# A change to a kernel

A Trainium2 kernel in raw Bass. Each change is traced through the code before it is run; then its result is given, and at the end why.

## The inputs

From the reference program:

~~~python
D_MODEL = 1024
BATCH = 1
SEQ = 512
DEPTH = 2
HEAD_DIM = 64
N_HEADS_A = D_MODEL // (2 * HEAD_DIM)
N_HEADS_B = D_MODEL // (2 * HEAD_DIM)
N_HEADS_C = D_MODEL // (2 * HEAD_DIM)
A_WIDTH = N_HEADS_A * HEAD_DIM
B_WIDTH = N_HEADS_B * HEAD_DIM
HYB_IN = 3 * A_WIDTH + 3 * B_WIDTH + N_HEADS_B
DIFF_QK = 2 * N_HEADS_C * HEAD_DIM
DIFF_V = N_HEADS_C * 2 * HEAD_DIM
D_FF = 2816
CONV_WIDTH = 3
ROPE_THETA = 10000.0
DILATED_PATTERNS = ((128, 1), (512, 4), (2048, 16))
BLOCK_Q = 128
NORM_EPS = 1e-6
SUBLN_EPS = 1e-5
N_EVEN = (DEPTH + 1) // 2
N_ODD = DEPTH // 2
D_MIX = D_MODEL
W_CONV = D_MIX // 4
W_GLA = D_MIX // 4
W_MLA = D_MIX // 4
W_CFM = D_MIX // 4
SC_WIDTH = 3
GLA_HEADS = 4
GLA_DV = W_GLA // GLA_HEADS
GLA_DK = GLA_DV // 2
GLA_LOWRANK = 16
GLA_TAU = 16.0
GLA_CHUNK = 64
MLA_HEADS = 4
MLA_V_DIM = W_MLA // MLA_HEADS
MLA_NOPE = 64
MLA_ROPE = 32
MLA_Q_RANK = 256
MLA_KV_RANK = 128
ROPE_BASE = 10000.0
Q_BLOCK = 128
CFM_WIDTH = 31
FFN_CONV_WIDTH = 3
def setup_inputs(seed=0):
    out = dict(first_inputs(seed))
    for name, value in second_inputs(seed + 1).items():
        if name != "x":
            out[name + "_2"] = value
    return out
def setup_inputs(seed=0):
    import zlib
    import numpy as np
    out = dict(_drawn_inputs(seed))
    spreads = {}
    factors = {'diff_subln': 3.844,
     'ffn_conv_b': 6.098,
     'b_gla_a_2': 8.0,
     'g_gla_head_2': 8.0,
     'g_mla_q_2': 8.0,
     'g_mla_kv_2': 7.305,
     'g_cfm_ln_2': 8.0,
     'b_cfm_ln_2': 8.0,
     'g_branch_2': 5.26}
    for name, (base, spread) in spreads.items():
        noise = np.random.default_rng([zlib.crc32(name.encode()), seed]).standard_normal(out[name].shape)
        drawn = base * np.exp(spread * noise) if base else spread * noise
        out[name] = __import__('jax').numpy.asarray(drawn.astype(out[name].dtype))
    for name, factor in factors.items():
        out[name] = (out[name] * factor).astype(out[name].dtype)
    return out
~~~

## The kernel

This version passes the check below. Parts that the changes do not touch are left out, as marked.

~~~python
import math
from contextlib import ExitStack
import concourse.bass as bass
from concourse import mybir
import numpy as np
F32 = mybir.dt.float32
F32R = mybir.dt.float32r
I32 = mybir.dt.int32
U8 = mybir.dt.uint8
ALU = mybir.AluOpType
ACT = mybir.ActivationFunctionType
P = 128
T = 512
NB = T // P
D = 1024
KD = D // P
# ... lines 17 to 19 left out
DH = 64
# ... lines 21 to 24 left out
NEG, BIG = -1e30, 3e38
# ... lines 26 to 38 left out
GROUPS = [("hyb_in", B1_IN, W8), ("out0a", KD, KH * P), ("out0b", KD, KH * P), *ffn_groups(0),
          ("diff_in", DIFF_IN, W8), ("out1a", KD, KH * P), ("out1b", KD, KH * P), *ffn_groups(1),
          ("mix_in0", MIX_IN, W8), ("out2a", KD, KH * P), ("out2b", KD, KH * P), *ffn_groups(2),
          ("mix_in1", MIX_IN, W8), ("out3a", KD, KH * P), ("out3b", KD, KH * P), *ffn_groups(3)]
FIRST = {name: sum(t for _, t, _ in GROUPS[:n]) for n, (name, _, _) in enumerate(GROUPS)}
WIDTH = [w for _, t, w in GROUPS for _ in range(t)]
# ... lines 45 to 85 left out
class Index:
    def __init__(self, n, i=None):
        self.n, self.i, self.slot = n, i, n % 2
    def at(self, k):
        return self.n + k if self.i is None else self.n + k + 2 * self.i
    def turn(self, k=0, by=1):
        v = by * (self.n // 2 + k)
        return v if self.i is None else v + by * self.i
    def after(self, k):
        return Index(self.n + k, self.i)
# ... lines 96 to 103 left out
        self.eng, self.sem, self.n, self.i, self.per = eng, sem, 0, None, 0
# ... lines 105 to 145 left out
def allocate(nc, ctx):
    b = Buffers()
    def sb(name, shape, dtype=F32):
        return ctx.enter_context(nc.sbuf_tensor(name, shape, dtype))
# ... lines 150 to 172 left out
    b.acc = sb("acc", [P, T])
# ... lines 174 to 191 left out
    b.n_lo, _ = at(low_at, "n_lo", [P, KD, T], F32R, n)
# ... lines 193 to 200 left out
    b.heads, _ = at(arena_at, "heads", [P, 16, T], F32R)
    b.qk, n = at(arena_at, "qk", [P, 16, T])
    b.v, n = at(arena_at, "v", [P, NB, D], F32, n)
# ... lines 204 to 210 left out
    b.cpad, _ = at(arena_at, "cpad", [P, 2, T + 2 * CPAD], F32, n)
    b.gate_in, _ = at(arena_at, "gate_in", [P, 4, T], F32, mx)
    b.probs2, n = at(arena_at, "probs2", [P, 6, T], F32, mx)
    b.pt2, n = at(arena_at, "pt2", [P, 2, NB, T], F32, n)
    b.scale4, _ = at(arena_at, "scale4", [P, 4, T], F32, n)
    b.decayed, _ = at(arena_at, "decayed", [P, 2, 2, T], F32, M_GG * T)
    b.G, b.X, b.S, b.O = (ctx.enter_context(nc.psum_tensor(f"bank_{x}", [P, 2, T], F32)) for x in "GXSO")
    def sem(name):
        return ctx.enter_context(nc.semaphore(name))
# ... lines 220 to 225 left out
    b.x_squared = sem("x_squared")
# ... lines 227 to 235 left out
    b.dve_order = sem("dve_order")
    b.act_order = sem("act_order")
    b.acc_ready = sem("acc_ready")
# ... lines 239 to 253 left out
    b.moment_squared = sem("moment_squared")
# ... lines 255 to 257 left out
    b.mean_taken = sem("mean_taken")
    b.normed = sem("normed")
    b.nhi_ready = sem("nhi_ready")
    b.nlo_ready = sem("nlo_ready")
# ... lines 262 to 268 left out
    b.posted = sem("posted")
    b.turned = [sem(f"turned{k}") for k in range(2)]
    b.roped = sem("roped")
    b.scored = sem("scored")
    b.masked = sem("masked")
    b.exped = sem("exped")
    b.scaled = sem("scaled")
    b.pt_ready = sem("pt_ready")
# ... lines 277 to 282 stand in the diff
    b.fox_in = sem("fox_in")
    b.fox_rows = nc.dram_tensor("fox_rows", (8, T), F32, kind="Internal").ap()
    b.lam = sem("lam")
    b.sub_sq = sem("sub_sq")
    b.sub_rs = sem("sub_rs")
    b.sub_tmp = sem("sub_tmp")
    b.angle = sem("angle")
    b.rope2 = sem("rope2")
# ... lines 291 to 334 left out
def group_tiles(name):
    return FIRST[name], next(t for n, t, _ in GROUPS if n == name)
# ... lines 337 to 349 left out
EARLY_TILES = 8
# ... lines 351 to 380 left out
def turn_halves(sp, b, a, n):
# ... lines 382 to 389 left out
    elif a.n:
        sp.wait_ge(b.sum_done, 3)
    else:
        sp.wait_ge(b.acc_ready, 1)
# ... lines 394 to 397 left out
def load_inputs(sp, b, a, names, weights):
    done = EARLY_TILES if a.n == 0 else 0
    for m in range(done, len(a.tiles) + TURN_LAG):
# ... lines 401 to 405 left out
def load_group(sp, b, name, weights, done=0):
    g0, tiles = group_tiles(name)
    width = WIDTH[g0]
    if name.startswith("out"):
        for m in range(done, tiles):
            load_tile(sp, b, Index(g0 + m), weights, m, width)
        return
    for i, g, g_next in pairs(sp, g0 + done, tiles - done):
        load_tile(sp, b, g, weights, 2 * i + done, width)
        load_tile(sp, b, g_next, weights, 2 * i + done + 1, width)
    if (tiles - done) % 2:
        load_tile(sp, b, Index(g0 + tiles - 1), weights, tiles - 1, width)
def split_lo(pool, b, g, width):
    pool.wait_ge(b.hi_ready, g.at(1))
    wait(pool, b.gemm_done, place_free(g))
    w = columns_of(g, width)
    pool.tensor_tensor(b.wlo[:, g.slot, w], b.raw[:, g.slot, w], b.whi[:, g.slot, w], ALU.subtract).then_inc(b.lo_ready, 1)
def split_lo_dve(dve, b, g):
# ... lines 424 to 429 stand in the diff
        return
    if name == "up1a":
        pool.wait_ge(b.lo_ready, g0)
# ... lines 433 to 443 stand in the diff
        done = 3
        pool.wait_ge(b.shifted, 8 * RAMPS.index(name) + 8)
        for m in range(2):
            split_lo(pool, b, Index(g0 + m), width)
        ramp_lo(pool, b, name)
    for i, g, g_next in pairs(pool, g0 + done, tiles - done):
        split_lo(pool, b, g, width)
        split_lo(pool, b, g_next, width)
    if (tiles - done) % 2:
        split_lo(pool, b, Index(g0 + tiles - 1), width)
# ... lines 454 to 456 left out
def ramp_lo(pool, b, name):
# ... lines 458 to 461 left out
    pool.wait_ge(b.nlo_ready, NORMS[n].nhi + KD)
# ... lines 463 to 475 left out
def split_hi(act, b, g, width=None):
# ... lines 477 to 479 left out
        width = WIDTH[g.n]
# ... lines 481 to 484 left out
def take(act, b, g, dst, scale=1.0, lead=True, width=None, ramp=False):
    act.wait_ge(b.gemm_done, g.at(1))
    act.activation(dst, b.G[:, g.slot, :], ACT.Copy, scale=scale).then_inc(b.evacuated, 1)
    if ramp:
        ramp_second_hi(act, b, g.after(2))
    elif lead:
        split_hi(act, b, g.after(2), width)
def take_scaled(dve, b, g, dst, scale=1.0):
    dve.wait_ge(b.gemm_done, g.at(1))
    dve.scalar_tensor_tensor(dst, b.G[:, g.slot, :], float(scale), b.rstd[:, :], ALU.mult, ALU.mult).then_inc(b.evacuated, 1)
def gemm(pe, b, g, hi, lo, pieces, ready=None, part=None, hi_at=0, lo_at=0, half=False, start=True):
# ... lines 496 to 498 left out
    out, at = b.G[:, g.slot, :], place(g.n)
    for k in part or range(pieces):
# ... lines 501 to 505 left out
        mm = pe.matmul(out, b.wlo[:, g.slot, w], hi[:, hi_at + k, :], start=False, stop=(k == pieces - 1))
    if half:
        mm.then_inc(b.half_free, 1)
    if part is None or part[-1] == pieces - 1:
        mm.then_inc(b.gemm_done, 1)
def gemm_n(pe, b, g):
    gemm(pe, b, g, b.n_hi, b.n_lo, KD)
def first_gemms_n(pe, b, g0, nlo, q=None):
    def ready(k):
        if q is not None and k == KH:
            norm_sum(pe, b, q)
        pe.wait_ge(b.nlo_ready, nlo + k + 1)
    gemm(pe, b, Index(g0), b.n_hi, b.n_lo, KD, ready)
    gemm_n(pe, b, Index(g0 + 1))
def ramp_slice_pe(pe, b, g, k, ready):
# ... lines 521 to 523 left out
    out, w = b.G[:, g.slot, :], slice(k * P, (k + 1) * P)
# ... lines 525 to 527 left out
    pe.wait_ge(b.nlo_ready, ready)
    mm = pe.matmul(out, b.whi[:, g.slot, w], b.n_lo[:, k, :], start=False, stop=(k == KD - 1))
    if k == KH - 1:
        mm.then_inc(b.half_free, 1)
    if k == KD - 1:
        mm.then_inc(b.gemm_done, 1)
def ramp_gemms_n(pe, b, name, nlo):
    g0 = FIRST[name]
# ... lines 536 to 544 left out
    gemm(pe, b, g, b.n_hi, b.n_lo, KD, None, range(KH), start=False)
# ... lines 546 to 548 left out
def norm_sum(pe, b, q):
    pe.wait_ge(b.acc_ready, q + 1)
    if q == 0:
        pe.matmul(b.S[:, 0, :], b.k["ones"], b.acc[:, :], start=True, stop=True).then_inc(b.sum_done, 1)
    else:
        pe.matmul(b.S[:, 0, :], b.k["ones"], b.acc[:, :], start=True, stop=False)
        pe.wait_ge(b.last_ready, q)
        pe.matmul(b.S[:, 0, :], b.k["ones"], b.sq[:, 0, :], start=False, stop=True).then_inc(b.sum_done, 1)
def rms_scale_act(act, b, link, q):
    exp_and_ln(act)
    act.wait_ge(b.sum_done, q + 1)
    link(act.activation(b.rstd[:, :], b.S[:, 0, :], ACT.Ln, bias=b.eps1, scale=1.0 / D))
    act.activation(b.rstd[:, :], b.rstd[:, :], ACT.Exp, scale=-0.5).then_inc(b.rstd_ready, 1)
def exp_and_ln(act):
    act.preload_act_table_set("natural_log_exp_and_others")
def gained_hi_act(act, b, gain, k):
    act.activation(b.n_hi[:, k, :], b.h[:, k, :], ACT.Copy, scale=v_(b, gain, k)).then_inc(b.nhi_ready, 1)
def gained_lo_dve(dve, b, gain, nhi, k):
    dve.wait_ge(b.nhi_ready, nhi + k + 1)
    dve.scalar_tensor_tensor(b.n_lo[:, k, :], b.h[:, k, :], v_(b, gain, k), b.n_hi[:, k, :], ALU.mult,
                             ALU.subtract).then_inc(b.nlo_ready, 1)
# ... lines 570 to 573 left out
        self.n, self.g0, self.gain, self.bias, self.nhi, self.split = n, FIRST[group], gain, bias, nhi, split
# ... lines 575 to 577 left out
        self.before = (n // 2 + n % 2) * len(WIDE_ADDS) + n // 2 * len(NARROW_ADDS)
# ... lines 579 to 593 left out
def norm_tile_pe(pe, b, x, m):
    def first(src, start=False):
        return pe.matmul(b.O[:, 0, :], b.k["ones"], src, start=start, stop=False)
    def second(src, start=False):
        return pe.matmul(b.S[:, 1, :], b.k["ones"], src, start=start, stop=False)
    if m == 2:
        pe.wait_ge(b.part_ready, x.n + 1)
        pe.matmul(b.S[:, 0, :], b.k["ones"], b.acc[:, :], start=True, stop=True).then_inc(b.part_summed, 1)
    if x.narrow and m == 6:
        pe.wait_ge(b.shift_summed, x.added("q1"))
        first(b.acc[:, :], True)
# ... lines 605 to 607 left out
    if x.plain:
        pe.wait_ge(b.plain_summed, 6)
        pe.matmul(b.O[:, 1, :], b.k["ones"], b.mixed[:, 1], start=True, stop=False)
# ... lines 611 to 620 left out
    else:
        pe.wait_ge(b.shift_summed, x.added("q6"))
        first(b.acc[:, :], True)
        second(b.mixed[:, 0], True)
    if x.plain:
        pe.wait_ge(b.plain_squared, KD)
        pe.matmul(b.O[:, 1, :], b.k["ones"], b.rstd[:, :], start=False, stop=True)
    pe.wait_ge(b.shifted, 8 * x.n + 8)
    pe.matmul(b.O[:, 0, :], b.k["ones"], b.h[:, 7, :], start=False, stop=True).then_inc(b.first_moment, 1)
# ... lines 630 to 635 left out
def norm_tile_act(act, b, x, m):
    for ahead in x.splits(m):
        split_hi(act, b, Index(x.g0 + ahead))
    if x.plain:
# ... lines 640 to 642 left out
        act.activation(b.mixed[:, 1] if m == 0 else b.rstd[:, :], b.h[:, m, :], ACT.Square).then_inc(b.plain_squared, 1)
        act.activation(b.h[:, m, :], b.h[:, m, :], ACT.Copy, scale=v_(b, "final_norm", m)).then_inc(b.gained, 1)
    if m == 2:
        act.wait_ge(b.part_summed, x.n + 1)
        act.activation(b.mean[:, :], b.S[:, 0, :], ACT.Copy, scale=1.0 / (2 * P)).then_inc(b.shift_ready, 1)
    if m == KD - 1:
        exp_and_ln(act)
    for k in x.shifts.get(m, ()):
# ... lines 651 to 654 left out
        act.activation(square_at(b, x, k), b.h[:, k, :], ACT.Square).then_inc(b.shift_squared, 1)
CENTRED = 2
def normed_bank(b, k):
    return (b.X[:, 0, :], b.X[:, 1, :], b.O[:, 1, :], b.S[:, 1, :])[k % 4]
def norm_centre_pool(pool, b, x):
    pool.wait_ge(b.mean_taken, x.n + 1)
    for k in range(CENTRED, KD):
        h = b.h[:, k, :]
        pool.wait_ge(b.shift_squared, 8 * x.n + k + 1)
        pool.tensor_tensor(h, h, b.mean[:, :], ALU.subtract).then_inc(b.centred, 1)
# ... lines 665 to 672 stand in the diff
    act.activation(b.S[:, 0, :], b.rstd[:, :], ACT.Exp, scale=-0.5).then_inc(b.scale_ready, 1)
    def biased(k):
        if x.split:
            act.wait_ge(b.nlo_ready, x.nhi + k + 1)
        act.activation(b.h[:, k, :], normed_bank(b, k), ACT.Identity, bias=v_(b, x.bias, k)).then_inc(b.h_ready, 1)
    for k in range(KD):
        act.wait_ge(b.normed, 8 * n + k + 1)
        if x.split:
# ... lines 681 to 689 left out
def norm_tile_dve(dve, b, x, m):
    n, h = x.n, [b.h[:, k, :] for k in range(KD)]
    def add(dst, one, two, name, before=None, shifted=0, squared=0):
# ... lines 693 to 701 left out
    if m == 1:
# ... lines 703 to 705 left out
        dve.tensor_tensor(b.acc[:, :], h[0], h[1], ALU.add).then_inc(b.part_ready, 1)
# ... lines 707 to 717 left out
    acc, total = b.acc[:, :], b.mixed[:, 0]
    if x.narrow and m == 4:
        add(acc, h[2], h[3], "d3", shifted=4)
# ... lines 721 to 726 left out
    if not x.narrow and m == 3:
        add(acc, h[2], h[3], "d3", shifted=4)
# ... lines 729 to 732 left out
    if not x.narrow and m == 5:
        add(acc, acc, h[4], "d4", "d3", shifted=5)
        add(total, total, square_at(b, x, 4), "q4", "q3", squared=5)
    if not x.narrow and m == 6:
        add(acc, acc, h[5], "d5", "d4", shifted=6)
        add(acc, acc, h[6], "d6", "d5", shifted=7)
        add(total, total, square_at(b, x, 5), "q5", "q4", squared=6)
        add(total, total, square_at(b, x, 6), "q6", "q5", squared=7)
def norm_end_dve(dve, b, x):
    n, h = x.n, [b.h[:, k, :] for k in range(KD)]
    def low(k):
        dve.wait_ge(b.nhi_ready, x.nhi + k + 1)
        dve.scalar_tensor_tensor(b.n_lo[:, k, :], normed_bank(b, k), v_(b, x.bias, k), b.n_hi[:, k, :], ALU.add,
                                 ALU.subtract).then_inc(b.nlo_ready, 1)
    dve.wait_ge(b.first_moment, n + 1)
    if x.plain:
        dve.tensor_scalar(b.mixed[:, 1], b.O[:, 1, :], EPS2 / D, EPS1 * EPS2, ALU.mult, ALU.add).then_inc(b.plain_summed, 1)
    dve.wait_ge(b.moment_squared, n + 1)
    dve.wait_ge(b.second_moment, n + 1)
    variance = dve.scalar_tensor_tensor(b.rstd[:, :], b.S[:, 1, :], 1.0 / D, b.acc[:, :], ALU.mult, ALU.subtract)
    if x.plain:
        variance.then_inc(b.plain_summed, 1)
# ... lines 755 to 760 stand in the diff
    dve.wait_ge(b.scale_ready, 2 * n + 2)
    for k in range(KD):
        if k < CENTRED:
            dve.wait_ge(b.dve_centred, CENTRED * n + k + 1)
        else:
            dve.wait_ge(b.centred, (KD - CENTRED) * n + k - CENTRED + 1)
        if k >= 4:
# ... lines 768 to 775 left out
    g0, tiles = group_tiles(name)
# ... lines 777 to 782 left out
    g0, tiles = group_tiles(name)
    width = WIDTH[g0]
# ... lines 785 to 798 left out
def products_dve(dve, b, name, alpha):
    g0, tiles = group_tiles(name)
    for i, g, g_next in pairs(dve, g0, tiles):
        for s, x in enumerate((g, g_next)):
            h = b.h[:, bass.ds(2 * i + s, 1), :].rearrange("p a t -> p (a t)")
            dve.wait_ge(b.gemm_done, x.at(1))
            dve.scalar_tensor_tensor(h, h, float(alpha), b.G[:, x.slot, :], ALU.mult, ALU.add).then_inc(b.evacuated, 1)
def squared_products_dve(dve, b, link, name, gain, nhi):
    g0, tiles = group_tiles(name)
    link(dve.memset(b.acc[:, :], 0.0))
    for k in range(tiles):
        if k == tiles - 1:
            dve.sem_inc(b.acc_ready, 1)
# ... lines 812 to 815 left out
        if k == tiles - 1:
            dve.sem_inc(b.last_ready, 1)
        else:
            link(dve.tensor_tensor(b.acc[:, :], b.acc[:, :], b.sq[:, 0, :], ALU.add))
# ... lines 820 to 822 left out
def ffn_up_pe(pe, b, name, nlo, q):
    g0, tiles = group_tiles(name)
    done = 2
    if name in RAMPS:
# ... lines 827 to 829 left out
        done = 4
    else:
        first_gemms_n(pe, b, g0, nlo, q)
    for i, g, g_next in pairs(pe, g0 + done, tiles - done):
# ... lines 834 to 836 left out
    g0, tiles = group_tiles(name)
    scaled = c0 < 2 * FC
    def chunk(g, g_next, c, j, width, width_next, ramp=False, gated=False):
# ... lines 840 to 870 left out
    g0, tiles = group_tiles(name)
# ... lines 872 to 921 left out
def ffn_dve(dve, b, link, f, gain=None, nhi=0, norm=None):
# ... lines 923 to 926 left out
    for half, tag in enumerate("ab"):
# ... lines 928 to 934 left out
        elif half == 0:
            products_dve(dve, b, f"down{f}{tag}", 1.0 if first_block else ALPHA)
        elif norm:
# ... lines 938 to 942 left out
def transpose_pe(pe, b, g, p, src):
    pe.wait_ge(b.evacuated, g.at(1))
    wait(pe, b.x_free[p.slot], p.turn())
    for j in range(NB):
        mm = pe.transpose(b.X[:, p.slot, j * P:(j + 1) * P], src[:, j * P:(j + 1) * P], b.k["ident"])
    mm.then_inc(b.posted, 1)
# ... lines 949 to 955 left out
    dve.tensor_copy(dst, b.X[:, p.slot, :].rearrange("p (j c) -> p j c", j=NB)).then_inc(b.x_free[p.slot], 1)
def rope_dve(dve, b, link, a, r, x, cos, sin):
    s = r % 2
    dve.wait_ge(b.turned[s], 64 * ((a.rope0 + r) // 2 + 1))
    link.mark(dve.tensor_tensor(x, x, cos, ALU.mult))
    link(dve.tensor_tensor(b.sq[:, s, :], b.sq[:, s, :], sin, ALU.mult))
    dve.tensor_tensor(x, x, b.sq[:, s, :], ALU.add).then_inc(b.roped, 1)
def at1(x, n):
# ... lines 964 to 975 stand in the diff
def hyb_in_act(act, b):
    for n in range(1, ATT_HYB.lead):
        split_hi(act, b, Index(ATT_HYB.g0 + n + 2))
def diff_in_act(act, b):
    for n in range(ATT_DIFF.lead):
        split_hi(act, b, Index(ATT_DIFF.g0 + n + 2))
def hyb_in_dve(dve, b, link):
# ... lines 983 to 994 left out
def forget_log_act(act, b, link):
    act.wait_ge(b.fox, 3)
    link(act.activation(forget(b, 3), forget(b, 2), ACT.Exp, scale=-1.0))
# ... lines 998 to 1013 left out
def input_take_dve(dve, b, a, n):
# ... lines 1015 to 1018 left out
    elif kind == "f":
# ... lines 1020 to 1040 left out
def inputs_pe(pe, b, a, step):
    for n, part in a.parts.get(step, ()):
        input_gemm_pe(pe, b, a, n, part)
    for n in follows(a, step):
        input_follow_pe(pe, b, a, n)
# ... lines 1046 to 1069 left out
        step = at // slices
# ... lines 1071 to 1086 left out
def count_posts(a, post, order):
    order = [x for x in order if x[0] != "in" or a.tiles[x[1]][0] == "v"]
    assert len(set(order)) == len(order) and all(kind != "v" for kind, _ in a.tiles[:a.lead - 1])
    a.in_posts = {n: post + order.index(("in", n)) for n, (kind, _) in enumerate(a.tiles) if kind == "v"}
    return order
class Attention:
    def __init__(self, n, heads, branches, causal, per_out, post):
# ... lines 1094 to 1099 left out
        self.steps = self.units + self.lag + 3
# ... lines 1101 to 1131 left out
def attention_pe(pe, b, a, taken, also=lambda step: None):
    for step in range(a.steps):
        u, w, t = step, step - a.lag - 1, step - a.lag
        if u < a.units:
            h, i = a.unit(u)
            for branch in range(a.branches):
                wait(pe, b.masked, max(a.read(u - 3 + a.branches, branch), a.masked0))
                products = a.scores(b, h, i, branch)
                for n, (q, k) in enumerate(products):
                    mm = pe.matmul(a.bank(b, u, branch)[:, 0:a.keys(i)], q, k, start=(n == 0), stop=(n == len(products) - 1))
            mm.then_inc(b.scored, 1)
        if 0 <= w < a.units and w % a.group == a.group - 1:
# ... lines 1144 to 1147 left out
            for j in range(NB):
                first = j * P if a.causal else 0
                for h in heads:
                    mm = pe.matmul(b.O[a.rows(h), (a.out0 + out) % 2, first:T], a.values(b, h, j), a.pt(b, h)[:, j, first:T],
                                   start=(j == 0), stop=(j == NB - 1), skip_group_check=True)
                    if j == NB - 1:
                        mm.then_inc(b.headed, 1)
        if 0 <= t < a.units:
# ... lines 1156 to 1159 left out
            for j in range(a.keys(i) // P):
                mm = pe.transpose(b.X[:, p.slot, j * P:(j + 1) * P], a.probs(b, t)[:, j * P:(j + 1) * P], b.k["ident"])
            mm.then_inc(b.posted, 1)
        also(step)
def attention_act(act, b, a, on_out, also=lambda step: None):
    for step in range(a.steps):
        u, t, w = step, step - a.lag, step - a.lag - 2
        if u < a.units:
            h, i = a.unit(u)
            for branch in range(a.branches):
                act.wait_ge(b.masked, a.read(u, branch))
                x, s = a.probs(b, u, branch)[:, 0:a.keys(i)], a.small(u, branch)
                ins = act.activation(x, x, ACT.Exp, bias=b.nmax[:, s:s + 1], scale=-1.0, accum_out=b.den[:, s:s + 1])
# ... lines 1173 to 1186 left out
def attention_dve(dve, b, a, link, on_out, also=lambda step: None):
    for step in range(a.steps):
# ... lines 1189 to 1196 left out
        for branch in range(a.branches):
            if u < a.units:
# ... lines 1199 to 1204 left out
                dve.tensor_tensor_reduce(out=a.probs(b, u, branch)[:, 0:n], in0=a.bank(b, u, branch)[:, 0:n],
                                         in1=a.mask(b, h, i)[:, 0:n], scale=-1.0, scalar=BIG, op0=ALU.add,
# ... lines 1207 to 1225 left out
DVE_SPLITS = FIRST["diff_in"] + 14
OUT_HYB = Halves(0, (0, KH, 2 * KH, 3 * KH))
OUT_DIFF = Halves(1, (0, KD, KH, KD + KH))
class HybridPairs:
    def __init__(self, post):
        self.n, self.pairs, self.lag, self.buffers, self.group = 0, 8, LAG[0], 3, NB
        self.units = self.pairs * NB
        self.steps = self.units + self.lag + 3
        self.g0 = FIRST["hyb_in"]
        plan_inputs(self, HYB_TILES, 4, 6, 4)
        order = []
        for step in range(self.steps):
# ... lines 1238 to 1258 left out
class DifferentialHeads:
    def __init__(self, post):
        self.n, self.heads, self.lag, self.buffers, self.group = 1, 8, LAG[1], 3, NB
        self.units = self.heads * NB
        self.steps = self.units + self.lag + 3
        self.unit0, self.scaled0, self.masked0, self.head0 = UNITS0[1], SCALED0[1], 64, HEADS0[1]
        self.g0 = FIRST["diff_in"]
        plan_inputs(self, DIFF_TILES, 4, 6, 8)
        order = []
        for step in range(self.steps):
# ... lines 1269 to 1293 left out
def hyb_scores_pe(pe, b, a, u):
# ... lines 1295 to 1298 left out
    for x in range(2):
        q, k = b.qk[a.rows(x), a.tile(o), i * P:(i + 1) * P], b.qk[a.rows(x), a.tile(o) + 4, 0:a.keys(i)]
        mm = pe.matmul(b.S[:, x, 0:a.keys(i)], q, k, start=True, stop=True)
    mm.then_inc(b.scored, 1)
def hyb_values_pe(pe, b, a, o):
# ... lines 1304 to 1306 left out
    if o >= 2:
        pe.wait_ge(b.nlo_ready, 8 + o - 1)
    for j in range(NB):
        for x in range(2):
            h = 2 * o + x
            mm = pe.matmul(b.O[a.rows(x), o % 2, j * P:T], b.v[:, j, h * DH:(h + 1) * DH], b.pt[:, x, j, j * P:T],
                           start=(j == 0), stop=(j == NB - 1), skip_group_check=True)
            if j == NB - 1:
                mm.then_inc(b.headed, 1)
def hyb_transposes_pe(pe, b, a, t):
    o, i = a.unit(t)
    for x in range(2):
# ... lines 1319 to 1321 left out
        for j in range(i + 1):
            mm = pe.transpose(b.X[:, p.slot, j * P:(j + 1) * P], b.probs[:, a.small(t, x), j * P:(j + 1) * P], b.k["ident"])
        mm.then_inc(b.posted, 1)
def hyb_attention_pe(pe, b):
    a = ATT_HYB
    for step in range(a.steps):
        u, w, t = step, step - a.lag - 1, step - a.lag
        if u < a.units:
            hyb_scores_pe(pe, b, a, u)
        if 0 <= w < a.units and w % NB == NB - 1:
# ... lines 1332 to 1342 stand in the diff
         None, x.at[0], x.at[1])
def out_part_pe(pe, b, x, m, part):
    gemm(pe, b, Index(x.b + m), b.heads, b.heads, KH,
         (lambda k: pe.wait_ge(b.nlo_ready, x.nlo + KH + k + 1)) if m == 0 else None, part, x.at[2], x.at[3])
def out_second_pe(pe, b, x):
    for m in range(2):
        out_part_pe(pe, b, x, m, range(KH - 1, KH))
    for m in range(2, KD):
        gemm(pe, b, Index(x.b + m), b.heads, b.heads, KH, None, None, x.at[2], x.at[3])
def hyb_attention_act(act, b, link):
    a, outa = ATT_HYB, FIRST["out0a"]
    for step in range(a.steps):
        u, t, w = step, step - a.lag, step - a.lag - 2
        if u < a.units:
            o, i = a.unit(u)
            for x in range(2):
# ... lines 1359 to 1361 left out
                ins = act.activation(y, y, ACT.Exp, bias=b.nmax[:, n:n + 1], scale=-1.0, accum_out=b.den[:, n:n + 1])
# ... lines 1363 to 1373 left out
        if w >= 0 and w % NB == NB - 1:
            o = w // NB
            act.wait_ge(b.headed, 2 * o + 2)
            act.activation(b.heads[:, a.tile(o), :], b.O[:, o % 2, :], ACT.Copy).then_inc(b.nhi_ready, 1)
# ... lines 1378 to 1391 left out
def out_second_act(act, b, x):
    for m in range(KD):
# ... lines 1394 to 1397 left out
        act.activation(b.sq[:, (m + 1) % 2, :], b.h[:, m, :], ACT.Square).then_inc(b.resid_squared, 1)
def hyb_attention_dve(dve, b, link):
    a, outa = ATT_HYB, FIRST["out0a"]
    for step in range(a.steps):
# ... lines 1402 to 1408 left out
        for x in range(2):
            if u < a.units:
# ... lines 1411 to 1418 left out
                dve.tensor_tensor_reduce(out=b.probs[:, n, 0:keys], in0=b.S[:, x, 0:keys], in1=a.mask(b, o, i, x)[:, 0:keys],
                                         scale=-1.0, scalar=BIG, op0=ALU.add, op1=ALU.min,
# ... lines 1421 to 1426 left out
        if w >= 0 and w % NB == NB - 1:
            o = w // NB
            dve.wait_ge(b.nhi_ready, 8 + o + 1)
            dve.tensor_tensor(b.heads[:, a.tile(o) + 4, :], b.O[:, o % 2, :], b.heads[:, a.tile(o), :],
                              ALU.subtract).then_inc(b.nlo_ready, 1)
# ... lines 1432 to 1445 left out
def residual_dve(dve, b, g, m):
    dve.wait_ge(b.gemm_done, g.n + 1)
    h = b.h[:, m, :]
    dve.tensor_tensor(h, h, b.G[:, g.slot, :], ALU.add).then_inc(b.evacuated, 1)
def out_second_dve(dve, b, link, x):
    link(dve.memset(b.acc[:, :], 0.0))
    for m in range(KD):
# ... lines 1453 to 1456 left out
        if m:
# ... lines 1458 to 1460 left out
            dve.tensor_tensor(b.acc[:, :], b.acc[:, :], b.sq[:, m % 2, :], ALU.add).then_inc(b.resid_summed, 1)
    dve.wait_ge(b.resid_summed, x.sums + KD - 1)
    dve.sem_inc(b.acc_ready, 1)
    gained_lo_dve(dve, b, x.gain, x.gained, KD - 1)
    dve.wait_ge(b.resid_squared, x.squares + KD)
    dve.sem_inc(b.last_ready, 1)
# ... lines 1467 to 1483 left out
def diff_scores_pe(pe, b, a, u):
# ... lines 1485 to 1489 left out
    for x in range(2):
        rows = slice(DH * x, DH * x + DH)
        mm = pe.matmul(b.S[:, x, 0:a.keys(i)], b.qk[rows, h, i * P:(i + 1) * P], b.qk[rows, KD + h, 0:a.keys(i)],
                       start=True, stop=True)
    mm.then_inc(b.scored, 1)
def diff_values_pe(pe, b, a, h):
# ... lines 1496 to 1498 left out
    for j in range(NB):
        mm = pe.matmul(b.O[:, h % 2, j * P:T], b.v[:, j, h * P:(h + 1) * P], b.pt[:, h % 2, j, j * P:T], start=(j == 0),
                       stop=(j == NB - 1), skip_group_check=True)
    mm.then_inc(b.headed, 1)
def diff_transposes_pe(pe, b, a, t):
# ... lines 1504 to 1507 left out
    for j in range(i + 1):
        mm = pe.transpose(b.X[:, p.slot, j * P:(j + 1) * P], b.probs[:, a.small(t, 0), j * P:(j + 1) * P], b.k["ident"])
    mm.then_inc(b.posted, 1)
# ... lines 1511 to 1515 left out
def diff_attention_pe(pe, b):
    a = ATT_DIFF
    for step in range(a.steps):
# ... lines 1519 to 1525 left out
        inputs_pe(pe, b, a, step)
# ... lines 1527 to 1529 left out
        if step == a.steps - 3:
# ... lines 1531 to 1533 left out
        if step == a.steps - 2:
            out_part_pe(pe, b, OUT_DIFF, 1, range(KH - 1))
def diff_attention_act(act, b, link):
    a = ATT_DIFF
    for step in range(a.steps):
        u, t = step, step - a.lag
        if u < a.units:
            h, i = a.unit(u)
            for x in range(2):
# ... lines 1543 to 1545 left out
                ins = act.activation(y, y, ACT.Exp, bias=b.nmax[:, n:n + 1], scale=-1.0, accum_out=b.den[:, n:n + 1])
# ... lines 1547 to 1558 left out
        if a.normed(step) is not None:
            h = a.normed(step)
            act.wait_ge(b.headed, a.head0 + h + 1)
            act.activation(b.mixed[:, h % 2, :], b.O[:, h % 2, :], ACT.Square).then_inc(b.sub_sq, 1)
# ... lines 1563 to 1568 left out
def head_root_act(act, b, link, a, h):
# ... lines 1570 to 1572 left out
    act.activation(b.mean[:, :], b.X[:, p.slot, :], ACT.Ln, bias=b.eps2, scale=1.0 / P).then_inc(b.x_free[p.slot], 1)
    taken_out(act, b, p)
    act.activation(b.mean[:, :], b.mean[:, :], ACT.Exp, scale=-0.5).then_inc(b.sub_rs, 1)
# ... lines 1576 to 1578 left out
def head_scale_dve(dve, b, h):
    dve.wait_ge(b.sub_rs, h + 1)
    if h >= 2:
        dve.wait_ge(b.nlo_ready, OUT_DIFF.nlo + h - 1)
    dve.scalar_tensor_tensor(b.ntmp[:, h % 2, :], b.O[:, h % 2, :], v_(b, "subln"), b.mean[:, :], ALU.mult,
                             ALU.mult).then_inc(b.sub_tmp, 1)
def head_lo_dve(dve, b, h):
    dve.wait_ge(b.nhi_ready, OUT_DIFF.nlo + h + 1)
    dve.tensor_tensor(b.heads[:, KD + h, :], b.ntmp[:, h % 2, :], b.heads[:, h, :], ALU.subtract).then_inc(b.nlo_ready, 1)
def diff_attention_dve(dve, b, link):
    a = ATT_DIFF
    for step in range(a.steps):
# ... lines 1591 to 1667 left out
SCAN_ACT = sum(u[3] == "act" for u in SCAN)
SCAN_DVE = len(SCAN) - SCAN_ACT
# ... lines 1670 to 1681 left out
def scan_scores_pe(pe, b, l, which, part=None):
# ... lines 1683 to 1691 left out
    for first in range(uses[0], uses[-1] + 1, 4):
        part = SCAN[first][2]
        for n in range(first, first + 4):
            if n >= 4:
                who = SCAN[n - 4][3]
                done = l * (SCAN_ACT if who == "act" else SCAN_DVE) + scan_count(n - 3, who)
                pe.wait_ge(b.g_copy_act if who == "act" else b.g_copy_dve, done)
        for j in range(2 if which == FAR[1] else NB):
            for n in range(first, first + 4):
# ... lines 1701 to 1706 left out
                mm = pe.matmul(out[:, j * width:(j + 1) * width], k[rows, s * P:(s + 1) * P], q[rows, t:t + width],
                               start=True, stop=True)
                if j == (1 if which == FAR[1] else NB - 1):
                    mm.then_inc(b.g_score, 1)
def scan_copy_act(act, b, l, which, only=None):
# ... lines 1712 to 1735 left out
def scan_decays_dve(dve, b, link, l, turn):
# ... lines 1737 to 1748 left out
    dve.sem_inc(b.g_diff, 1)
def scan_exp_act(act, b, l, turn):
    act.wait_ge(b.g_diff, l * len(LEVELS) + turn + 1)
    x = decayed(b, turn)
    act.activation(x, x, ACT.Exp, scale=1.0 / GLA_TAU).then_inc(b.g_exp, 1)
def scan_mask_dve(dve, b, l, level):
    for n, (lev, h, _, _) in enumerate(SCAN):
# ... lines 1756 to 1772 left out
def ones_pe(pe, b, p, ones, tiles):
    free_bank(pe, b, p)
    for n, x in enumerate(tiles):
        mm = pe.matmul(b.X[:, p.slot, :], b.k[ones], x, start=(n == 0), stop=(n == len(tiles) - 1))
    mm.then_inc(b.posted, 1)
# ... lines 1778 to 1781 left out
MLA_SCALE = (MLA_NOPE + MLA_ROPE) ** -0.5
# ... lines 1783 to 1789 left out
def mixer_pe(pe, b, l):
    g0 = FIRST[f"mix_in{l}"]
# ... lines 1792 to 1836 left out
    for j in range(NB):
        mm = pe.matmul(latent_values(b)[:, j // 2, j % 2], b.mx[:, M_CKV, j * P:(j + 1) * P], b.ukv[:, 2 * P:],
                       start=True, stop=True)
        if j % 2:
            mm.then_inc(b.latent_v, 1)
    for m in UQ_ORDER:
        p = x_at(l, "UQ", m)
        free_bank(pe, b, p)
        for k in range(2):
            mm = pe.matmul(b.X[:, p.slot, :], b.uq[:, k, m * P:(m + 1) * P], b.mx[:, M_CQ + k, :], start=(k == 0),
                           stop=(k == 1))
        mm.then_inc(b.posted, 1)
# ... lines 1849 to 1852 left out
    for pair in range(2):
        for j in range(NB):
            for h in (2 * pair, 2 * pair + 1):
                rows, at = slice(DH * (h % 2), DH * (h % 2) + DH), (h * NB + j) * T
                mm = pe.matmul(b.O[rows, pair, :], b.mx[:, M_GV + pair, j * P + DH * (h % 2):j * P + DH * (h % 2) + DH],
                               b.scores_t[:, at:at + T], start=(j == 0), stop=(j == NB - 1), skip_group_check=True)
                if j == NB - 1:
                    mm.then_inc(b.g_pv, 1)
# ... lines 1861 to 1899 left out
def mix_out_pe(pe, b, l, half, m, part):
    at = KH * (half == "b")
    gemm(pe, b, Index(FIRST[f"out{2 + l}{half}"] + m), b.n_hi, b.n_lo, KH,
         (lambda k: pe.wait_ge(b.nlo_ready, 56 + 24 * l + at + k + 1)) if m == 0 else None, part, at, at)
# ... lines 1904 to 1907 left out
    g0 = FIRST[f"mix_in{l}"]
# ... lines 1909 to 1920 left out
def mixer_act(act, b, link, l, mixw):
    g0 = FIRST[f"mix_in{l}"]
# ... lines 1923 to 1942 left out
    link(act.activation(x, x, ACT.Exp, scale=-1.0))
# ... lines 1944 to 1956 left out
    for turn, level in enumerate(LEVELS):
# ... lines 1958 to 1965 left out
        if turn == 6:
            act.wait_ge(b.evacuated, g0 + M_CQ + 2)
            for src, dst in ((M_CKV, b.sq[:, 0, :]), (M_CQ, b.sq[:, 1, :]), (M_CQ + 1, b.mixed[:, 0, :])):
                act.activation(dst, b.mx[:, src, :], ACT.Square).then_inc(b.mla_sq, 1)
# ... lines 1970 to 1972 left out
    for d, (dst, n) in enumerate(((b.rstd, P), (b.mean, 2 * P))):
        p = x_at(l, "SUMS", d)
        act.wait_ge(b.posted, p.at(1))
        act.activation(dst[:, :], b.X[:, p.slot, :], ACT.Ln, bias=b.eps2, scale=1.0 / n).then_inc(b.x_free[p.slot], 1)
    for d, dst in enumerate((b.rstd, b.mean)):
        taken_out(act, b, x_at(l, "SUMS", d))
        act.activation(dst[:, :], dst[:, :], ACT.Exp, scale=-0.5).then_inc(b.mla_rs, 1)
# ... lines 1980 to 1985 left out
    for m in UQ_ORDER:
        p = x_at(l, "UQ", m)
        act.wait_ge(b.posted, p.at(1))
        if m < 2:
            act.activation(b.mla_q[0:MLA_NOPE, 2 * m, :], b.X[0:MLA_NOPE, p.slot, :], ACT.Copy, scale=MLA_SCALE)
            act.activation(b.mla_q[0:MLA_NOPE, 2 * m + 1, :], b.X[MLA_NOPE:, p.slot, :], ACT.Copy,
                           scale=MLA_SCALE).then_inc(b.x_free[p.slot], 1)
        else:
            act.activation(b.mx[:, M_CKV, :], b.X[:, p.slot, :], ACT.Copy, scale=MLA_SCALE).then_inc(b.x_free[p.slot], 1)
# ... lines 1995 to 1999 left out
    for j in range(2):
        act.wait_ge(b.g_out, 2 * l + j + 1)
        act.activation(b.mixed[:, j, :], b.mx[:, M_GK + j, :], ACT.Square).then_inc(b.head_sq, 1)
    def also(step):
        if step == LATE_STEPS - 1:
            tile(LATE_TILES)
        if step == 2:
            for j, dst in enumerate((b.rstd, b.mean)):
                p = x_at(l, "HEAD", j)
                act.wait_ge(b.posted, p.at(1))
                act.activation(dst[:, :], b.X[:, p.slot, :], ACT.Ln, bias=b.eps2, scale=1.0 / DH).then_inc(b.x_free[p.slot], 1)
        if step == 3:
            p = x_at(l, "MEAN")
            act.wait_ge(b.posted, p.at(1))
            act.activation(b.acc[:, :], b.X[:, p.slot, :], ACT.Copy, scale=1.0 / (2 * P)).then_inc(b.x_free[p.slot], 1)
            for j, dst in enumerate((b.rstd, b.mean)):
                taken_out(act, b, x_at(l, "HEAD", j))
                act.activation(dst[:, :], dst[:, :], ACT.Exp, scale=-0.5).then_inc(b.head_rs, 1)
        if step == 5:
            act.wait_ge(b.cfm_c, l + 1)
            for j in range(2):
                act.activation(b.mixed[:, j, :], b.mx[:, M_A + j, :], ACT.Square).then_inc(b.cfm_sq, 1)
        if step == 9:
            p = x_at(l, "VAR")
            act.wait_ge(b.posted, p.at(1))
            act.activation(b.acc[:, :], b.X[:, p.slot, :], ACT.Ln, bias=b.eps2, scale=1.0 / (2 * P)).then_inc(b.x_free[p.slot], 1)
        if step == 10:
            taken_out(act, b, x_at(l, "VAR"))
            act.activation(b.acc[:, :], b.acc[:, :], ACT.Exp, scale=-0.5).then_inc(b.cfm_rs, 1)
        if step == 14:
# ... lines 2030 to 2033 left out
            exp_and_ln(act)
# ... lines 2035 to 2043 left out
        if step == ATT_MLA[l].steps - 2:
            branch_squares_act(act, b, l, 3)
        if step == ATT_MLA[l].steps - 1:
# ... lines 2047 to 2056 left out
def branch_squares_act(act, b, l, n):
    number, tile = BRANCHES[n]
    done, count = {0: (b.y_a, l + 1), 1: (b.y_b, 2 * (l + 1)), 3: (b.y_d, 2 * (l + 1)), 2: (b.out_taken, 2 + 2 * l)}[number]
    act.wait_ge(done, count)
    if n:
        act.wait_ge(b.posted, x_at(l, f"BRANCH{n - 1}").at(1))
    for j in range(2):
        act.activation(b.sq[:, j, :], b.mx[:, tile + j, :], ACT.Square).then_inc(b.br_sq, 1)
def branch_take_act(act, b, l, n):
    p = x_at(l, f"BRANCH{n}")
    act.wait_ge(b.posted, p.at(1))
    act.activation(b.scale4[:, n, :], b.X[:, p.slot, :], ACT.Ln, bias=b.eps2, scale=1.0 / (2 * P)).then_inc(b.x_free[p.slot], 1)
def branch_act(act, b, l, n):
    taken_out(act, b, x_at(l, f"BRANCH{n}"))
    act.activation(b.scale4[:, n, :], b.scale4[:, n, :], ACT.Exp, scale=-0.5).then_inc(b.br_rs, 1)
# ... lines 2072 to 2077 left out
def branch_scale_dve(dve, b, l, n):
# ... lines 2079 to 2082 left out
    if n >= 2:
        dve.wait_ge(b.nlo_ready, 56 + 24 * l + 2 * n - 2)
# ... lines 2085 to 2087 left out
def branch_lo_dve(dve, b, l, n):
    for j in range(2):
        k = 2 * n + j
        dve.wait_ge(b.nhi_ready, 56 + 24 * l + k + 1)
        dve.tensor_tensor(b.n_lo[:, k, :], branch_tmp(b, n, j), b.n_hi[:, k, :], ALU.subtract).then_inc(b.nlo_ready, 1)
def mix_residual_dve(dve, b, g, m, alpha):
    dve.wait_ge(b.gemm_done, g.n + 1)
    h = b.h[:, m, :]
    dve.scalar_tensor_tensor(h, h, float(alpha), b.G[:, g.slot, :], ALU.mult, ALU.add).then_inc(b.evacuated, 1)
# ... lines 2097 to 2111 left out
def mixer_dve(dve, b, link, l):
    g0 = FIRST[f"mix_in{l}"]
# ... lines 2114 to 2120 left out
    dve.sem_inc(b.gate_abs, 1)
# ... lines 2122 to 2128 left out
    dve.sem_inc(b.decay_ready, 1)
    for turn in range(4):
        scan_decays_dve(dve, b, link, l, turn)
    def taps(turn):
        first = sum(TAPS[:turn])
        with dve.Fori(0, TAPS[turn]) as i:
            for j in range(2):
                dve.wait_ge(b.conv_tap[j], l * CFM_W + 1 + first + i)
                dve.scalar_tensor_tensor(b.O[:, j, :], b.cpad[:, j, bass.ds(i + (first + 1), T)],
                                         v_(b, f"cfm_dw{l}", 2 * i + (2 * first + 2 + j)), b.O[:, j, :], ALU.mult,
                                         ALU.add).then_inc(b.conv_tap[j], 1)
    def last_tap():
        k = CFM_W - 1
        assert sum(TAPS) == k - 1
        for j in range(2):
            dve.wait_ge(b.conv_tap[j], l * CFM_W + k)
            dve.scalar_tensor_tensor(b.mx[:, M_A + j, :], b.cpad[:, j, k:k + T], v_(b, f"cfm_dw{l}", 2 * k + j),
                                     b.O[:, j, :], ALU.mult, ALU.add).then_inc(b.conv_tap[j], 1)
# ... lines 2147 to 2150 left out
    for j in range(2):
        dve.tensor_scalar(b.O[:, j, :], b.cpad[:, j, 0:T], v_(b, f"cfm_dw{l}", j), None,
# ... lines 2153 to 2176 left out
    dve.sem_inc(b.cfm_u, 1)
# ... lines 2178 to 2184 left out
    for j in range(2):
        dve.wait_ge(b.g_pv, 4 * l + 2 * j + 2)
        dve.tensor_copy(b.mx[:, M_GK + j, :], b.O[:, j, :]).then_inc(b.g_out, 1)
# ... lines 2188 to 2193 left out
    def also(step):
# ... lines 2195 to 2198 left out
        if step in (1, 2, 3):
            for j in range(2):
                short_conv(j, step - 1)
        if step == 4:
# ... lines 2203 to 2205 left out
            dve.sem_inc(b.y_a, 1)
            taken_out(dve, b, x_at(l, "MEAN"))
            for j in range(2):
                link(dve.tensor_tensor(b.mx[:, M_A + j, :], b.mx[:, M_A + j, :], b.acc[:, :], ALU.subtract))
            dve.sem_inc(b.cfm_c, 1)
# ... lines 2211 to 2220 left out
        if step == 11:
            for j in range(2):
                dve.wait_ge(b.cfm_rs, l + 1)
                x = b.mx[:, M_A + j, :]
                dve.scalar_tensor_tensor(x, x, v_(b, f"cfm_g{l}", j), b.acc[:, :], ALU.mult, ALU.mult).then_inc(b.cfm_n, 1)
        for n, (scale, low) in enumerate(((8, 10), (10, 12), (18, 20))):
            if step == scale:
# ... lines 2228 to 2233 left out
    def on_out(pair):
        dve.wait_ge(b.headed, HEADS0[2 + l] + 2 * pair + 2)
        dve.tensor_copy(b.mx[:, M_GV + pair, :], b.O[:, pair, :]).then_inc(b.out_taken, 1)
    attention_dve(dve, b, ATT_MLA[l], link, on_out, also)
    branch_scale_dve(dve, b, l, 3)
    branch_lo_dve(dve, b, l, 3)
def start_dve(dve, b, link):
    def weights_lo(g):
        dve.wait_ge(b.hi_ready, g.n + 1)
        dve.tensor_tensor(b.wlo[:, g.slot, 0:W8], b.raw[:, g.slot, 0:W8], b.whi[:, g.slot, 0:W8],
                          ALU.subtract).then_inc(b.lo_ready, 1)
# ... lines 2245 to 2250 stand in the diff
        gained_lo_dve(dve, b, "attn_norm0", 0, k)
# ... lines 2252 to 2257 stand in the diff
    dve.sem_inc(b.acc_ready, 1)
# ... lines 2259 to 2264 stand in the diff
        gained_hi_act(act, b, "attn_norm0", k)
        if k == 1:
            split_hi(act, b, Index(0))
    split_hi(act, b, Index(1))
    for k in range(KD):
        act.activation(square_buffer(b, k), b.h[:, k, :], ACT.Square).then_inc(b.x_squared, 1)
    split_hi(act, b, Index(2))
def program(nc, x, const, vec, glmask, lam, mixw, pos, weights, out):
    with ExitStack() as ctx:
# ... lines 2274 to 2276 left out
        def _(sp):
            load_start(sp, b, weights["hyb_in"], x, const, vec, lam, glmask, pos)
            for name, _, _ in GROUPS:
# ... lines 2280 to 2289 left out
        def _(pool):
            for name, _, _ in GROUPS:
# ... lines 2292 to 2297 left out
        def _(pe):
# ... lines 2299 to 2311 left out
        def _(act):
# ... lines 2313 to 2332 left out
        def _(dve):
# ... lines 2334 to 2367 left out
    rot, width = np.zeros((P, P)), MLA_ROPE
# ... lines 2369 to 2390 left out
def ffn_arrays(n, up, down):
    gate_up = up.reshape(D, 2, FC, P).transpose(0, 2, 1, 3).reshape(D, 2 * FF)
# ... lines 2393 to 2425 left out
    width = 512
# ... lines 2427 to 2429 left out
def arrays_of(x):
    w, v = x["hyb_w_in"][0], {}
    v["hyb_in"] = weight_tiles(columns(w, *[part for tile in HYB_TILES for part in hybrid_columns(*tile)]))
    v["diff_in"] = weight_tiles(columns(x["diff_w_qkv"][0], *[("qkv".index(kind) * D + P * o, P) for kind, o in DIFF_TILES]))
# ... lines 2434 to 2436 left out
    for l in range(LAYERS):
# ... lines 2438 to 2442 left out
        rows = [x["w_out_2"][l][2 * P * n:2 * P * (n + 1)] for n, _ in BRANCHES]
# ... lines 2444 to 2450 left out
    return {"x": np.ascontiguousarray(x["x"][0].T).reshape(KD, P, T), "const": constant_columns(), "vec": small_vectors(x),
            "glmask": level_masks(), "lam": np.ascontiguousarray(x["diff_lambda"][0].T), "mixw": np.stack(small),
            "pos": x["positions_2"].reshape(1, T), **{f"w_{n}": v[n] for n, _, _ in GROUPS}}
def kernel(**inputs):
# ... lines 2455 to 2461 left out
    program(nc, aps["x"], aps["const"], aps["vec"], aps["glmask"], aps["lam"], aps["mixw"], aps["pos"],
            {n: aps[f"w_{n}"] for n, _, _ in GROUPS}, out)
    r = run_bass_kernel_spmd(nc, [arrays], core_ids=[0])
    return np.ascontiguousarray(r.results[0]["out"].reshape(D, T).T).reshape(1, T, D)
~~~

## The check

Each version is built for the chip and then run in the instruction-level simulator with its race detector on. The run must end, and the outputs must be finite and agree with the reference within bounds. A version can fail by a data race, a semaphore race, a deadlock, NaN or inf, wrong values, a read of memory that it has not written, or a refusal by the build. The simulator fills memory that was never written with NaN and refuses most reads of bytes that still belong to an earlier tile. The race detector takes semaphore waits and drains, with what follows from them, as order. Queue order serves between TensorE's matmuls and transposes, except in the row-tile case below; on another engine it does not order a compute instruction's write after an earlier compute instruction's read, whatever the distance. It also counts as data races, when nothing orders them, two engines on one PSUM bank and 32-partition quadrant, reads included; two matmuls from different row tiles of one tiling mode into one bank and quadrant; and two Pool instructions in which different Q7 cores both read or both write the same 16 partitions, the cores being counted from each operand's start partition. A wait on an engine's compute instruction covers its earlier compute instructions. Most reads of SBUF or PSUM bytes last written under another tensor's name are refused, padding included.

## Change 1, to the kernel above

~~~diff
--- before.py
+++ after.py
@@ -277,6 +277,8 @@
     b.headed = sem("headed")
     b.out_taken = sem("out_taken")
     b.fox = sem("fox")
+    b.zeroed = sem("zeroed")
+    b.zeros_read = sem("zeros_read")
     b.dve_centred = sem("dve_centred")
     b.fox_masked = sem("fox_masked")
     b.fox_out = sem("fox_out")
@@ -424,6 +426,7 @@
     w = columns_of(g, WIDTH[g.n])
     dve.wait_ge(b.hi_ready, g.n + 1)
     dve.tensor_tensor(b.wlo[:, g.slot, w], b.raw[:, g.slot, w], b.whi[:, g.slot, w], ALU.subtract).then_inc(b.lo_ready, 1)
+FOLLOWED = {"up0a": 16 + KD, "diff_in": 24 + KD, "up1a": 40 + KD}
 def split_lo_group(pool, b, name):
     g0, tiles = group_tiles(name)
     if name.startswith("out1"):
@@ -433,11 +436,16 @@
     width, done = WIDTH[g0], 0
     if g0 == 0:
         pool.wait_ge(b.lo_ready, 2)
+        pool.wait_ge(b.acc_ready, 1)
         done = 2
     if name.startswith("out"):
         for m in range(tiles):
             split_lo(pool, b, Index(g0 + m), width)
         return
+    if name in FOLLOWED:
+        split_lo(pool, b, Index(g0), width)
+        pool.wait_ge(b.nlo_ready, FOLLOWED[name])
+        done = 1
     if name == "diff_in":
         tiles = DVE_SPLITS - g0
     if name in RAMPS:
@@ -665,8 +673,8 @@
 def norm_end_act(act, b, x):
     n = x.n
     act.wait_ge(b.first_moment, n + 1)
+    act.activation(b.acc[:, :], b.O[:, 0, :], ACT.Square, scale=1.0 / D).then_inc(b.moment_squared, 1)
     act.activation(b.mean[:, :], b.O[:, 0, :], ACT.Copy, scale=1.0 / D).then_inc(b.mean_taken, 1)
-    act.activation(b.acc[:, :], b.O[:, 0, :], ACT.Square, scale=1.0 / D).then_inc(b.moment_squared, 1)
     act.wait_ge(b.variance_ready, n + 1)
     act.activation(b.rstd[:, :], b.rstd[:, :], ACT.Ln, bias=b.zero if x.plain else b.eps2).then_inc(b.scale_ready, 1)
     act.wait_ge(b.scale_ready, 2 * n + 1)
@@ -755,6 +763,7 @@
         dve.wait_ge(b.plain_summed, 8)
         variance = dve.tensor_tensor(b.rstd[:, :], b.rstd[:, :], b.mixed[:, 1], ALU.add)
     variance.then_inc(b.variance_ready, 1)
+    dve.wait_ge(b.mean_taken, n + 1)
     for k in range(CENTRED):
         dve.wait_ge(b.shift_squared, 8 * n + k + 1)
         dve.scalar_tensor_tensor(h[k], b.O[:, 0, :], -1.0 / D, h[k], ALU.mult, ALU.add).then_inc(b.dve_centred, 1)
@@ -964,12 +973,17 @@
     return x[:, n, :] if isinstance(n, int) else x[:, bass.ds(n, 1), :].rearrange("p a t -> p (a t)")
 def hyb_in_pe(pe, b):
     a = ATT_HYB
+    pe.wait_ge(b.zeroed, 1)
+    for _ in range(START_FILL):
+        mm = pe.matmul(b.G[:, 1, :], b.acc[:, 0:P], b.acc[:, :], start=True, stop=True)
+    mm.then_inc(b.zeros_read, 1)
     gemm(pe, b, Index(a.g0), b.n_hi, b.n_lo, KD, lambda k: pe.wait_ge(b.nlo_ready, k + 1))
     gemm(pe, b, Index(a.g0 + 1), b.n_hi, b.n_lo, KD, None, range(KD // 2))
     pe.wait_ge(b.square_in, 16)
     norm_sum(pe, b, 0)
     gemm(pe, b, Index(a.g0 + 1), b.n_hi, b.n_lo, KD, None, range(KD // 2, KD))
     inputs_start_pe(pe, b, a)
+START_FILL = 5
 def diff_in_pe(pe, b):
     first_gemms_n(pe, b, ATT_DIFF.g0, 24, 2)
     inputs_start_pe(pe, b, ATT_DIFF)
@@ -1332,11 +1346,14 @@
             hyb_values_pe(pe, b, a, w // NB)
         if 0 <= t < a.units:
             hyb_transposes_pe(pe, b, a, t)
-        inputs_pe(pe, b, a, step)
         m = step - a.out_step
+        if m != 1:
+            inputs_pe(pe, b, a, step)
         if 0 <= m < KD:
             out_first_pe(pe, b, OUT_HYB, m)
-        elif step >= a.steps - 2:
+        if m == 1:
+            inputs_pe(pe, b, a, step)
+        if step >= a.steps - 2:
             out_part_pe(pe, b, OUT_HYB, step - a.steps + 2, range(KH - 1))
 def out_first_pe(pe, b, x, m):
     gemm(pe, b, Index(x.a + m), b.heads, b.heads, KH, (lambda k: pe.wait_ge(b.nlo_ready, x.nlo + k + 1)) if m == 0 else None,
@@ -2245,6 +2262,7 @@
     for n, value in enumerate((1.0, EPS1, EPS2, 0.0)):
         link(dve.memset(b.small[:, n:n + 1], value))
     link(dve.memset(b.acc[:, :], 0.0))
+    dve.sem_inc(b.zeroed, 1)
     dve.wait_ge(b.gains_in, 16)
     for k in range(KD):
         dve.wait_ge(b.x_in[k * X_LOADS // KD], 16)
@@ -2252,6 +2270,7 @@
         if k == 1:
             weights_lo(Index(0))
     weights_lo(Index(1))
+    dve.wait_ge(b.zeros_read, 1)
     for k in range(KD):
         dve.wait_ge(b.x_squared, k + 1)
         link(dve.tensor_tensor(b.acc[:, :], b.acc[:, :], square_buffer(b, k), ALU.add))
@@ -2259,6 +2278,7 @@
 def square_buffer(b, k):
     return (b.mixed, b.sq, b.ntmp, b.vst)[k // 2][:, k % 2]
 def start_act(act, b):
+    exp_and_ln(act)
     act.wait_ge(b.gains_in, 16)
     for k in range(KD):
         act.wait_ge(b.x_in[k * X_LOADS // KD], 16)
~~~

### Trace

**Step 1. The hunks.**
- Two semaphores, `zeroed` and `zeros_read`.
- `FOLLOWED`: Pool thresholds on `nlo_ready` for `up0a`, `diff_in`, `up1a`.
- `split_lo_group`: Pool waits `acc_ready` 1 in the first group; a followed group splits tile g0, waits, then starts at `done = 1`.
- `norm_end_act`: the Square into `acc` moves ahead of the Copy into `mean`; both read bank O[:,0].
- `norm_end_dve`: new wait on `mean_taken` before the centring loop.
- `hyb_in_pe`: five fp32 matmuls of `acc` into G slot 1, with a wait and an increment; `START_FILL = 5`.
- `hyb_attention_pe`: at m = 1 `inputs_pe` follows `out_first_pe`; `elif` becomes `if`.
- `start_dve`: increments `zeroed`, waits `zeros_read`.
- `start_act`: an activation table preload.

**Step 2. Does PE read `acc` before it is zero?** DVE runs `link(dve.memset(b.acc[:, :], 0.0))`, then `dve.sem_inc(b.zeroed, 1)`. The sem_inc is a sequencer increment, and the Trainium skill, on the PSUM page, warns that such an increment does not signal completion of the engine's work. So the order depends on `link` waiting. Its body is left out. The printed uses need an immediate wait: `link(...)` on `b.sq` in `rope_dve` is followed at once by an add that reads it, and `start_dve` ends with `link(tensor_tensor acc)` then `sem_inc(b.acc_ready, 1)`, whose consumer is PE. With that wait the memset has landed before `zeroed` is 1. PE waits for 1, so all five matmuls read written zeros under the name `acc`.

**Step 3. The fill's operands, bank and reverse hazard.** The stationary is [128,128] F32, the moving [128,512] F32, the output one 2 KiB bank, G[:,1]. `norm_sum` already passes `b.acc[:, :]` as a moving operand in F32, so both sides are of one type. Each fill has start and stop, and leaves zeros. Next in that bank is `gemm(pe, b, Index(a.g0 + 1), ..., range(KD // 2))`, with k from 0, so its first matmul overwrites. Both are TensorE in queue order. The printed readers of G slot 1 wait `gemm_done` 2, which the fills do not increment. DVE then writes `acc` in the summing loop only after `dve.wait_ge(b.zeros_read, 1)`; that increment is on the fifth matmul and covers the other four. The write-after-read is ordered.

**Step 4. Can the start lock up?** PE needs `zeroed`, given before DVE waits on `gains_in`. DVE needs `zeros_read`, which asks nothing else of PE. Pool now needs `lo_ready` 2 and `acc_ready` 1 before tile 2. `acc_ready` comes from DVE after eight `x_squared`; ACT makes those after splitting tiles 0 and 1 and before `split_hi(act, b, Index(2))`. Tiles 0 and 1 get their low parts from DVE's `weights_lo`. Nothing there uses Pool's tile 2. Could SP hold an x load behind a tile load that needs `lo_ready` 3? That third split also waits for a weight slot to be free, hence for gemm 0, which takes `nlo_ready` 8 and so all of x. No cycle appears. The wait for 1 on `acc_ready` can be met only by its first increment.

**Step 5. The `FOLLOWED` numbers.** Counts of `nlo_ready`: hyb_in takes 1 to 8; the hybrid heads use base 8 (`dve.wait_ge(b.nhi_ready, 8 + o + 1)`), giving 9 to 16; the up0a norm 17 to 24; `diff_in` has base 24, so 25 to 32; differential heads 33 to 40; up1a 41 to 48; the mix_in0 norm 49 to 56, agreeing with the later base 56. Thresholds 24, 32, 48 agree.

**Step 6. Does `nlo_ready` 24 need Pool's tile g0+1?** PE's first gemm uses tile g0, split before the wait. Inside it `norm_sum` waits `acc_ready` and `last_ready`, from DVE and its residual work. The out0b gemms use weights Pool has already split. On ACT, the high parts of tile g+2 are split along with tile g; for the last out0b tile, g0-1, that is g0+1. High part g0+2 needs the slot of gemm g0, which itself needs all eight low activations. So neither ACT nor raw loading needs low g0+1 before 24. `diff_in` after down0b and `up1a` after out1b have the same shape. The bodies of `split_hi` and `load_tile` are left out; the slot reasoning uses `g.slot` as printed and `place_free`, whose body is left out too.

**Step 7. Odd starts of the loops.** For diff_in, tiles becomes 14 and done 1: 13 remain, six pairs cover offsets 1 to 12, and `(tiles - done) % 2` adds `Index(g0 + 13)`. First pair is g0+1, g0+2; a middle i = 3 gives g0+7, g0+8; i = 5 gives g0+11, g0+12. Slot is n % 2, and adding 2i leaves it fixed. If an up group has an even count, the remainder is odd and gets its last tile; if odd, pairs finish it. `at` adds 2i and `turn` adds i for either parity. The ramps already enter with done = 3.

**Step 8. The swapped ACT instructions.** Formerly `moment_squared` covered the earlier Copy. Now DVE can pass it while the Copy still reads O[:,0]. Does DVE touch that bank then? The variance reads S[:,1] and `acc`; the plain branch reads O[:,1], another bank. The first DVE read of O[:,0] is `dve.scalar_tensor_tensor(h[k], b.O[:, 0, :], ...)`, now behind `dve.wait_ge(b.mean_taken, n + 1)`. So two engines reading one bank, which the Trainium skill's PSUM page counts as a collision, are kept apart. Pool reads `mean` after the same semaphore. Both ACT writes still follow `first_moment`, which covers PE's earlier reads of `acc`. ACT increments `mean_taken` without waiting for DVE, so no cycle.

**Step 9. The PE reorder.** Were steps of out_first and `a.steps - 2` to overlap, the old `elif` would have skipped a part that out_second continues from k = KH-1 without a start; the passing code therefore has no overlap, and `if` selects the same steps. At m = 1 a new input gemm cannot be pending: out0a tile 0 already ran, and `gemm_done` counts in index order. Only follow work moves. Its posts stay after `hyb_transposes_pe` and before the next step's, since out_first posts nothing. `out_first_pe` at m = 1 needs the last input tile evacuated and its own weights, which precede the follow's result. ACT and DVE schedules at that step are partly left out; the printed lines show no cycle.

**Step 10. The preload.** `exp_and_ln(act)` repeats a call used elsewhere. Copy and Square follow; the Trainium skill says the compiler loads a missing set where needed. No buffer is touched.

**Step 11. Forecast.** No fault follows from the printed lines. The riskiest new access is the fill's read of `acc` against DVE's sum, closed by `dve.wait_ge(b.zeros_read, 1)`; next is DVE's O[:,0] read, closed by the `mean_taken` wait. What doubt remains lies in the hidden schedule around m = 1. The version is expected to pass.

Verdict before the run: it passes the check (chance of passing: 88 in 100).

### Result

The version passed the check. It also gave the right result on a Trainium2 chip.

## Why change 1 passed

A near version failed with a data race:

~~~text
RaceCondition: Single-core race (core 0)
WRITE(acc) without proper synchronization with prior op READ(acc) which is PE instruction #8, but this WRITE is only synchronized with PE instructions through #0.
Prior Instruction I-1816 :  PE Matmult out=[dt.float32@bank_G_set+512:[[1024, 128], [1, 512]]] in=[dt.float32@acc_set:[[512, 128], [1, 512]], dt.float32@acc_set:[[512, 128], [1, 128]]] start_tensor_calc=True stop_tensor_calc=True tile_size=(128, 128) tile_position=(0, 0) 
[cut]
~~~

From that version to this one:

~~~diff
--- before.py
+++ after.py
@@ -976,6 +976,6 @@
     pe.wait_ge(b.zeroed, 1)
     for _ in range(START_FILL):
-        pe.matmul(b.G[:, 1, :], b.acc[:, 0:P], b.acc[:, :], start=True, stop=True)
-    pe.nop().then_inc(b.zeros_read, 1)
+        mm = pe.matmul(b.G[:, 1, :], b.acc[:, 0:P], b.acc[:, :], start=True, stop=True)
+    mm.then_inc(b.zeros_read, 1)
     gemm(pe, b, Index(a.g0), b.n_hi, b.n_lo, KD, lambda k: pe.wait_ge(b.nlo_ready, k + 1))
     gemm(pe, b, Index(a.g0 + 1), b.n_hi, b.n_lo, KD, None, range(KD // 2))
@@ -984,5 +984,5 @@
     gemm(pe, b, Index(a.g0 + 1), b.n_hi, b.n_lo, KD, None, range(KD // 2, KD))
     inputs_start_pe(pe, b, a)
-START_FILL = 8
+START_FILL = 5
 def diff_in_pe(pe, b):
     first_gemms_n(pe, b, ATT_DIFF.g0, 24, 2)
~~~

The riskiest place is the turnover of `acc`. PE reads it as both operands of the fill matmuls, and DVE then overwrites it in `link(dve.tensor_tensor(b.acc[:, :], b.acc[:, :], square_buffer(b, k), ALU.add))`. In this version `mm.then_inc(b.zeros_read, 1)` sits on the last fill matmul and DVE waits `dve.wait_ge(b.zeros_read, 1)` before its loop. That wait covers the last matmul and, by the stated rule of the check, PE's earlier ones.

The near version kept the DVE wait but raised the semaphore with `pe.nop().then_inc(b.zeros_read, 1)`. Its message names a Matmult reading `acc` twice, shapes [128,512] and [128,128], into `bank_G_set+512`, which is the fill into `b.G[:, 1, :]`. The printed part of the message does not name the WRITE's instruction; likely it is DVE's first add. It was ordered only "through #0", so the nop's increment carried no order for the matmuls.

The deciding rule is on the PSUM page: a nop is a sequencer instruction, and its increment can fire while a matmul is in flight, so the increment belongs on the producing instruction. The message agrees. The other delicate read, DVE's of `b.O[:, 0, :]`, is held by `dve.wait_ge(b.mean_taken, n + 1)`.

The trace in hindsight. Step 3 decided it: it placed the increment "on the fifth matmul", which is what the near version lacked, and paired it with DVE's wait, which the near version had. It did not remark that an increment on a nop would not do, though step 2 cited that rule for `dve.sem_inc`. The recounts hold: thresholds 24, 32 and 48, and for `diff_in` 13 tiles left, six pairs over offsets 1 to 12 and a last one at 13.

Step 2 rested on the unprinted body of `link`; step 3's overwrite by the gemm on left-out lines of `gemm`; step 6 on `split_hi` and `load_tile`; step 9 on partly hidden ACT and DVE schedules. The pass settles these for the check, the doubt around m = 1 included.

To carry over. When a matmul is added that reads a buffer another engine will soon overwrite, check that the semaphore releasing the buffer is raised by the last reading matmul or a later compute instruction of its engine, and not by a nop behind it with no wait or drain between.
